# A change to a kernel

A Trainium2 kernel in raw Bass. Each change is traced through the code before it is run; then its result is given, and at the end why.

## The inputs

From the reference program:

~~~python
D_MODEL = 1024
BATCH = 1
SEQ = 256
DEPTH = 2
DEC_BATCH = 8
DEC_SEQ = 4
PAST_LEN = 256
PAGE_SIZE = 128
N_A_LAYERS = DEPTH // 2
N_B_LAYERS = DEPTH - N_A_LAYERS
GDN_DK = 128
GDN_DV = 128
GDN_HEADS = D_MODEL // GDN_DK
GDN_QK = GDN_HEADS * GDN_DK
GDN_VW = GDN_HEADS * GDN_DV
GDN_CONV_CH = 2 * GDN_QK + GDN_VW
GDN_IN = GDN_CONV_CH + GDN_VW + 2 * GDN_HEADS
CONV_W = 4
GDN_CHUNK = 64
DIFF_HEADS = 8
DIFF_DH = D_MODEL // (2 * DIFF_HEADS)
ROPE_THETA = 10000.0
Q_BLOCK = 128
N_GROUPS = 4
EXP_PER_GROUP = 8
N_EXPERTS = N_GROUPS * EXP_PER_GROUP
D_FF_EXPERT = 512
TOP_K = 2
MOE_BLOCK = 128
EPS = 1e-6
kernel_name = 'yoco_gdn_diffattn_hmoe_step'
F32 = jnp.float32
~~~

The reference program's inputs, by name, type and shape:

~~~text
x_prompt: float32 [1, 256, 1024]
x_sample: float32 [8, 4, 1024]
state_delta: float32 [1, 8, 8, 128, 128]
state_conv: float32 [1, 8, 3, 3072]
cache_k: float32 [20, 128, 8, 128]
cache_v: float32 [20, 128, 8, 128]
page_table: int32 [8, 2]
norm_a: float32 [1, 1024]
w_in_a: float32 [1, 1024, 4112]
conv_w_a: float32 [1, 4, 3072]
a_log: float32 [1, 8]
dt_bias: float32 [1, 8]
onorm_a: float32 [1, 128]
w_out_a: float32 [1, 1024, 1024]
kv_norm: float32 [1024]
w_kv: float32 [1024, 2048]
norm_b: float32 [1, 1024]
w_q_b: float32 [1, 1024, 1024]
lam_b: float32 [1, 4, 64]
subln_b: float32 [1, 128]
w_out_b: float32 [1, 1024, 1024]
norm_m: float32 [2, 1024]
w_rg: float32 [2, 1024, 4]
b_rg: float32 [2, 4]
w_re: float32 [2, 1024, 32]
b_re: float32 [2, 32]
w_gate_e: float32 [2, 32, 1024, 512]
w_up_e: float32 [2, 32, 1024, 512]
w_down_e: float32 [2, 32, 512, 1024]
final_norm: float32 [1024]
~~~

## The kernel

This version passes the check below. Parts that the changes do not touch are left out, as marked.

~~~python
import math
from contextlib import ExitStack
import numpy as np
import concourse.bass as bass
from concourse import mybir
F32 = mybir.dt.float32
U32 = mybir.dt.uint32
I32 = mybir.dt.int32
ACT = mybir.ActivationFunctionType
ALU = mybir.AluOpType
AX = mybir.AxisListType
D_MODEL = 1024
SEQ = 256
DEC_BATCH = 8
DEC_SEQ = 4
# ... lines 16 to 32 left out
T_DEC = DEC_BATCH * DEC_SEQ
T_ALL = SEQ + T_DEC
TILE_ROWS = [128, 128, T_DEC]
TOK_TILES = len(TILE_ROWS)
KT = D_MODEL // 128
# ... lines 38 to 47 left out
def shape_constants():
# ... lines 49 to 51 left out
    c["ones"] = np.ones((128, 128))
# ... lines 53 to 65 left out
CW_COLS = SEQ + CONV_W - 1 + DEC_BATCH * (DEC_SEQ + CONV_W - 1)
DEC0 = SEQ + CONV_W - 1
DEC_STRIDE = DEC_SEQ + CONV_W - 1
# ... lines 69 to 72 left out
def gdn_constants():
    c = {}
    p = np.arange(128)
    same = (p[:, None] // DEC_SEQ) == (p[None, :] // DEC_SEQ)
# ... lines 77 to 82 left out
    c["dec_seq"] = (p[:, None] // DEC_SEQ) == np.arange(DEC_BATCH)[None, :]
# ... lines 84 to 90 left out
    for x, name in enumerate(("sel_w", "sel_q")):
        picks = [(tok == 16 * w + lane % 16) & (lane % 32 // 16 == x) & (lane // 32 == lane % 16 // DEC_SEQ) for w in range(2)]
        c[name] = np.stack([np.tile(v, (1, 4 if x == 0 else 1)) for v in picks], 1)
    c["row_seq"] = (lane % T_DEC) // DEC_SEQ == 2 * (lane // T_DEC) + np.arange(2)[None, :]
    return c
DELTA_ONLY = ("upto", "floor", "dec_same", "dec_seq", "levels", "rep", "sel_w", "sel_q", "row_seq")
def gdn_phase(nc, m):
    ctx, sems = ExitStack(), []
    with ctx:
        def sb(name, shape, dt=F32):
            return ctx.enter_context(nc.sbuf_tensor(f"gdn_{name}", shape, dt))
# ... lines 102 to 104 left out
        NT, rows, H = TOK_TILES, TILE_ROWS, HEADS
        at = [slice(128 * t, 128 * t + rows[t]) for t in range(NT)]
        resid, ident, ones = m["resid"], m["ident"], m["ones"]
# ... lines 108 to 119 left out
        cin = early(2, 3, CW_COLS)
# ... lines 121 to 140 left out
        rdiag = Sn.rearrange("p a b c -> p (a b c)")[:, D_MODEL:D_MODEL + T_ALL]
# ... lines 142 to 145 left out
        gain = sb("gain", [128, KT])
# ... lines 147 to 179 left out
        small = sb("small", [128, 1 + H // 2])
        c = sb("consts", [128, m["gdn_width"]])
        start, own = 0, {}
        for name, cols in m["gdn_cols"].items():
            own[name] = c[:, start:start + cols]
            start += cols
        upto, floor, dec_same, dec_seq = own["upto"], own["floor"], own["dec_same"], own["dec_seq"]
        levels = own["levels"].rearrange("p (n i) -> p n i", n=LEVELS)
# ... lines 188 to 199 stand in the diff
            "ends_T ends_kept kd_kept ends_stored Sd_in Sn_decayed uB_made Sn_made Sn_kept S_stored wout_in part_made part_kept out_made out_kept v").split()}
        w_in = m["w_in_a"][0].rearrange("(p t) n -> p t n", t=KT)
        heads_of = [w_in[:, :, j * D_MODEL:(j + 1) * D_MODEL] for j in range(4)]
        slot_in = [s["q_in"], s["k_in"], s["v_in"], s["z_in"]]
        st_conv = m["state_conv"][0].rearrange("b j c -> (b j) c").rearrange("r (s c) -> r s c", s=3)
        cv_w = m["conv_w_a"][0].rearrange("j (s c) -> j s c", s=3)
        st_delta = m["state_delta"][0].rearrange("b h k v -> k h b v")
        out_delta = m["sd_sample"][0].rearrange("b h k v -> k h b v")
# ... lines 208 to 211 left out
        def WQ_prompt(a, x):
            return WQ[:, a, SEQ * x:SEQ * x + SEQ]
        def WQ_dec(a):
            return WQ[:, a, 2 * SEQ:].rearrange("p (w x c) -> p w x c", w=2, x=2)
# ... lines 216 to 221 left out
        def dec_cols(a, j):
            return cin[:, a, j, DEC0:].rearrange("p (b c) -> p b c", c=DEC_STRIDE)
# ... lines 224 to 229 left out
        def _(sp):
            def load(p, j):
                if p:
                    sp.wait_ge(s["proj"], 8 * (p - 1) + (4 + j if j < 3 else 8))
# ... lines 234 to 245 left out
            def load_decays(p):
# ... lines 247 to 250 left out
                for x in range(2):
                    sp.dma_start(rows_b[:, x], m["decay_rows"][x:x + 1, 2 * p:2 * p + 2, :].broadcast_to([128, 2, T_ALL])).then_inc(s["rows_in"], 16)
            def store_ends(p):
                sp.wait_ge(s["ends_kept"], 2 * p + 2)
                sp.dma_start(out_conv_p[:, :, 256 * p:256 * p + 256], ends_tok[0:3]).then_inc(s["ends_stored"], 16)
                sp.dma_start(out_conv[:, :, 256 * p:256 * p + 256], ends_tok[3:27]).then_inc(s["ends_stored"], 16)
            def store_states(p):
                sp.wait_ge(s["S2_kept"], 2 * p + 2)
                sp.dma_start(out_delta_p[:, 2 * p:2 * p + 2, :], S2[:, :, :]).then_inc(s["S_stored"], 16)
                sp.wait_ge(s["Sn_kept"], 4 * p + 4)
# ... lines 261 to 270 stand in the diff
            sp.dma_start(ab_bias[:, 0, :], m["a_log"][0:1, :].broadcast_to([128, H])).then_inc(s["ab_in"], 16)
            sp.dma_start(ab_bias[:, 1, :], m["dt_bias"][0:1, :].broadcast_to([128, H])).then_inc(s["ab_in"], 16)
            load_rows(0)
            load(0, 2)
            sp.dma_start(c[:], m["consts_dram"][:, m["width"]:]).then_inc(s["own_in"], 16)
            load(0, 3)
            sp.dma_start(onorm[:], m["onorm_a"].rearrange("a v -> v a")).then_inc(s["onorm_in"], 16)
            load_states(0)
# ... lines 279 to 283 left out
            sp.dma_start(m["consts"][:, 256:], m["consts_dram"][:, 256:m["width"]]).then_inc(s["consts_in"], 16)
# ... lines 285 to 289 left out
            for p in range(PAIRS):
# ... lines 291 to 299 left out
                if p == PAIRS - 2:
                    sp.wait_ge(s["proj"], 8 * PAIRS)
# ... lines 302 to 315 left out
            sp.wait_ge(s["consts_in"], 16)
        @block.gpsimd
        def _(pool):
            P = nc.gpsimd
            for a in range(2):
                P.memset(cin[:, a, :, 0:CONV_W - 1], 0.0).then_inc(s["prior_kept"], 1)
            pool.wait_ge(s["own_in"], 16)
            def tails(p):
                if p:
                    pool.wait_ge(s["ends_T"], 2 * p)
                for a in range(2):
                    pool.wait_ge(s["proj_kept"], 12 * p + 6 * a + 6)
                    pool.wait_ge(s["rows_kept"], 2 * p + 2)
                    P.tensor_copy(ends[:, a, :, 0:3], cin[:, a, :, SEQ:SEQ + 3]).then_inc(s["ends_copied"], 1)
                    for j in range(3):
                        P.tensor_copy(ends[:, a, j, 3:27].rearrange("p (b c) -> p b c", c=3), dec_cols(a, j)[:, :, DEC_SEQ:]).then_inc(s["ends_copied"], 1)
            def decay(p, a):
# ... lines 333 to 336 left out
                P.tensor_tensor(Sn[:, a], Sd[:, a], eLast[:, 2:, 2 * p + a:2 * p + a + 1].broadcast_to([128, DEC_BATCH, DK]), ALU.mult).then_inc(s["Sn_decayed"], 1)
            def spread(p, a):
# ... lines 339 to 341 left out
                P.tensor_tensor(uB[:, a], u[:, a, 2, :].unsqueeze(1).broadcast_to([128, 2, DK]),
                                row_seq.unsqueeze(2).broadcast_to([128, 2, DK]), ALU.mult).then_inc(s["uB_made"], 1)
            tails(0)
            for p in range(PAIRS):
                more = p + 1 < PAIRS
                decay(p, 0)
                decay(p, 1)
                if more:
                    tails(p + 1)
                for a in range(2):
                    spread(p, a)
        @block.scalar
# ... lines 354 to 359 stand in the diff
                r = rows[t]
                act.wait_ge((s["x_in0"], s["x_in1"], s["x_in2"])[t], 16)
                if t:
                    act.wait_ge(s["squares"], t + 1)
                A.activation(sq[0:r, :], resid[0:r, t, :], ACT.Square, accum_out=ss[0:r, t:t + 1]).then_inc(s["squares"], 1)
            act.wait_ge(s["squares"], NT + 1)
            A.activation(ss[:, :], ss[:, :], ACT.Sqrt, scale=1.0 / D_MODEL, bias=small[:, 0:1]).then_inc(s["roots"], 1)
            def evacuate(p, i):
                a, j = UNITS[i]
                act.wait_ge(s["proj"], 8 * p + i + 1)
                src = PB[i % 2]
                if j < 3:
                    if p:
                        act.wait_ge(s["conv_done"], 6 * (p - 1) + 3 * a + j + 1)
                        act.wait_ge(s["ends_copied"], 8 * (p - 1) + 4 * a + 4)
                    A.copy(cin[:, a, j, 3:3 + SEQ], src[:, 0:SEQ]).then_inc(s["proj_kept"], 1)
                    A.copy(dec_cols(a, j)[:, :, 3:], src[:, SEQ:T_ALL].rearrange("p (b c) -> p b c", c=DEC_SEQ)).then_inc(s["proj_kept"], 1)
                else:
                    A.copy(ozT[:, 2 * p + a, :], src[:, 0:T_ALL]).then_inc(s["z_kept"], 1)
# ... lines 379 to 382 left out
            def silu_qkv(p, a):
# ... lines 384 to 386 left out
                A.activation(qkv[:, a, :, 0:SEQ], acc[:, a, :, 0:SEQ], ACT.Silu).then_inc(s["silued"], 1)
                A.activation(qkv[:, a, :, SEQ:].rearrange("p s (b c) -> p s b c", c=DEC_SEQ),
                             acc[:, a, :, DEC0:].rearrange("p s (b c) -> p s b c", c=DEC_STRIDE)[:, :, :, 0:DEC_SEQ], ACT.Silu).then_inc(s["silued"], 1)
            def logs(p):
                for a in range(2):
                    for j in range(2):
                        act.wait_ge(s["sums2"], 4 * p + 2 * a + j + 1)
                        A.activation(rn[:, a, j, :], PB[j][:, 0:T_ALL], ACT.Ln, bias=small[:, 0:1]).then_inc(s["logs2"], 1)
# ... lines 395 to 400 left out
            def roots(p):
# ... lines 402 to 418 left out
            def turned(p):
# ... lines 420 to 430 left out
                for a in range(2):
                    h = 2 * p + a
                    kt, vt = CB[0][0:T_DEC, 256 * a:256 * a + 128], CB[0][0:T_DEC, 256 * a + 128:256 * a + 256]
                    for dst, src, by in ((vb, vt, beta), (kg, kt, beG), (kd, kt, eL)):
                        A.activation(dst[0:T_DEC, a, 2, :], src, ACT.Copy, scale=by[0:T_DEC, 2, h:h + 1]).then_inc(s["kv_kept"], 1)
            def keep_Y(p, n, a):
# ... lines 437 to 439 left out
                elif p:
                    act.wait_ge(s["TU_made"], 12 * p)
                A.copy(Y[:, a], YB[a][:, 0:256].rearrange("p (t i) -> p t i", t=2)).then_inc(s["Y_kept"], 1)
                if n == 1:
                    A.copy(Y2[:, a, :], YB[a][0:T_DEC, 256:288]).then_inc(s["Y_kept"], 1)
            def keep_ends(p):
                for a in range(2):
                    act.wait_ge(s["ends_T"], 2 * p + a + 1)
                    if p and a == 0:
# ... lines 449 to 455 stand in the diff
            A.activation(gt[:], gt[:], ACT.Exp).then_inc(s["exp_out"], 1)
            A.activation(beta[:], beta[:], ACT.Exp).then_inc(s["exp_out"], 1)
            A.activation(ab_bias[:, 0, :], ab_bias[:, 0, :], ACT.Exp).then_inc(s["exp_out"], 1)
            evacuate(0, 2)
            act.wait_ge(s["soft_in"], 1)
            A.activation(gt[:], gt[:], ACT.Ln).then_inc(s["soft_out"], 1)
            evacuate(0, 3)
            evacuate(0, 4)
# ... lines 464 to 467 left out
            for i in range(5, 8):
                evacuate(0, i)
# ... lines 470 to 472 left out
            evacuate(1, 0)
            logs(0)
            roots(0)
            decays(0)
            evacuate(1, 1)
            for p in range(PAIRS):
# ... lines 479 to 481 left out
                if more:
                    for place in ("kv", "KQ"):
                        if place in done:
                            evacuate(p + 1, done[place])
                for n in range(1, LEVELS):
# ... lines 487 to 490 left out
                    if more and n in done:
                        evacuate(p + 1, done[n])
                if p:
                    silu_z(p)
                if more:
                    silu_qkv(p + 1, 0)
                    evacuate(p + 1, 6)
                    silu_qkv(p + 1, 1)
                    A.activation(small[:, 1 + p:2 + p], small[:, 0:1], ACT.Ln).then_inc(s["warm"], 1)
                    evacuate(p + 1, 7)
                    logs(p + 1)
                head_logs(p)
                if more:
                    roots(p + 1)
# ... lines 505 to 507 left out
        def _(dve):
            V = nc.vector
            n_links = [0]
            def link(ins):
                n_links[0] += 1
                ins.then_inc(s["v"], 1)
                dve.wait_ge(s["v"], n_links[0])
            V.memset(idle, 0.0).then_inc(s["idle_set"], 1)
            link(V.memset(small[:], EPS))
            V.memset(ss[:], 1.0).then_inc(s["squares"], 1)
# ... lines 518 to 520 left out
            dve.wait_ge(s["gain_in"], 16)
            dve.wait_ge(s["ident_in"], 16)
            for t in range(NT):
                for j in range(2):
                    dve.wait_ge(s["xT_made"], 2 * t + (j + 1 if t < 2 else 2))
                    bank, w = (PB, NB, YB)[t], rows[t]
                    V.tensor_tensor(xT[:, 4 * j:4 * j + 4, at[t]], bank[j][:, 0:4 * w].rearrange("p (k r) -> p k r", k=4),
                                    gain[:, 4 * j:4 * j + 4].unsqueeze(2).broadcast_to([128, 4, w]), ALU.mult).then_inc(s["xT_kept"], 1)
            dve.wait_ge(s["roots"], 1)
            link(V.reciprocal(ss[:, :], ss[:, :]))
            for t in range(NT):
                r = rows[t]
# ... lines 533 to 541 stand in the diff
                r = rows[t]
                link(V.tensor_copy(ab[0:r, t, :], NB[0][0:r, 16 * t:16 * t + 16]))
            def all_tiles(x):
                return x.unsqueeze(1).broadcast_to([128, NT, H])
            link(V.tensor_scalar(beta[:], ab[:, :, 0:H], -1.0, None, ALU.mult))
            link(V.tensor_tensor(g[:], ab[:, :, H:], all_tiles(ab_bias[:, 1, :]), ALU.add))
            link(V.tensor_scalar(gt2[:], g[:], -1.0, None, ALU.mult))
            V.tensor_tensor(gt[:], gt2[:], g[:], ALU.min).then_inc(s["exp_in"], 1)
            link(V.tensor_scalar(g[:], g[:], 0.0, None, ALU.max))
            dve.wait_ge(s["exp_out"], 3)
            V.tensor_scalar(gt[:], gt[:], 1.0, None, ALU.add).then_inc(s["soft_in"], 1)
            link(V.tensor_scalar(beta[:], beta[:], 1.0, None, ALU.add))
            link(V.reciprocal(beta[:], beta[:]))
            dve.wait_ge(s["soft_out"], 1)
            dve.wait_ge(s["own_in"], 16)
            dve.wait_ge(s["onorm_in"], 16)
# ... lines 558 to 560 left out
            V.tensor_tensor(decg[:], g[0:T_DEC, 2, :].unsqueeze(1).broadcast_to([T_DEC, DEC_BATCH, H]),
                            dec_seq[0:T_DEC, :].unsqueeze(2).broadcast_to([T_DEC, DEC_BATCH, H]), ALU.mult).then_inc(s["gates_made"], 1)
            def conv_rows(p):
# ... lines 564 to 569 left out
                for a in range(2):
                    ins = V.tensor_copy(cin[:, a, :, DEC0:].rearrange("p s (b c) -> p s b c", c=DEC_STRIDE)[:, :, :, 0:3],
                                        v[:, a, :, 0:24].rearrange("p s (b c) -> p s b c", c=3))
                    ins.then_inc(s["rows_kept"], 1) if a else None
            def conv(p, i):
                a, j = UNITS[i]
                dve.wait_ge(s["rows_kept"], 2 * p + 2)
                dve.wait_ge(s["proj_kept"], 12 * p + 2 * i + 2)
                if p:
                    dve.wait_ge(s["silued"], 4 * (p - 1) + 2 * a + 2)
                for tap in range(CONV_W):
                    src = cin[:, a, j, tap:tap + ACC_COLS]
# ... lines 582 to 586 left out
            def squares(p, a):
# ... lines 588 to 606 left out
            def product(p, a):
# ... lines 608 to 611 left out
                V.tensor_tensor(KQD[:, a], NB[a][:, :].rearrange("p (t x i) -> p t x i", t=2, x=2),
                                D[:, a, 0:256].rearrange("p (t i) -> p t i", t=2).unsqueeze(2).broadcast_to([128, 2, 2, 128]), ALU.mult).then_inc(s["kqd_made"], 1)
# ... lines 614 to 617 left out
                link(V.tensor_tensor(M[:, 0, a], KQD[:, a, :, 0, :], levels[:, 0, :].unsqueeze(1).broadcast_to([128, 2, 128]), ALU.mult))
                V.tensor_tensor(TU[:, a, :, 1, :], ident[:, :].unsqueeze(1).broadcast_to([128, 2, 128]), M[:, 0, a], ALU.subtract).then_inc(s["lev_made"], 1)
            def dec_product(p):
# ... lines 621 to 624 left out
                link(V.tensor_tensor(KQD2[:], CB[1][0:T_DEC, 0:4 * T_DEC].rearrange("p (a x i) -> p a x i", a=2, x=2),
                                     D[0:T_DEC, :, 256:].unsqueeze(2).broadcast_to([T_DEC, 2, 2, T_DEC]), ALU.mult))
                for n in range(2):
                    last = V.tensor_tensor(M2[:, :, n, :], KQD2[:, :, 0, :], levels[0:T_DEC, n, 0:T_DEC].unsqueeze(1).broadcast_to([T_DEC, 2, T_DEC]), ALU.mult)
                link(last)
                V.tensor_tensor(TU2[:, :, 1, :], ident[0:T_DEC, 0:T_DEC].unsqueeze(1).broadcast_to([T_DEC, 2, T_DEC]), M2[:, :, 0, :], ALU.subtract).then_inc(s["lev_made"], 1)
            def mask(p, n):
# ... lines 632 to 635 left out
                V.tensor_tensor(M[:, n % 2].rearrange("p a t i -> p (a t) i"), KQD[:, :, :, 0, :].rearrange("p a t i -> p (a t) i"),
                                levels[:, n, :].unsqueeze(1).broadcast_to([128, 4, 128]), ALU.mult).then_inc(s["masked"], 1)
# ... lines 638 to 647 left out
            def update(p, n, a):
                dve.wait_ge(s["TU_made"], 12 * p + 2 * (n - 1) + a + 1)
                if n < LEVELS - 1:
                    t_part = part(TU[:, a, :, 0, :], n, 0)
                    V.tensor_tensor(t_part, t_part, packed(CB[a][:, 0:128], n), ALU.subtract).then_inc(s["TU_kept"], 1)
                u_part = part(TU[:, a, :, 1, :], n, 1)
                V.tensor_tensor(u_part, u_part, packed(CB[a][:, 128:256], n), ALU.subtract).then_inc(s["TU_kept"], 1)
                if n == 1:
                    V.tensor_tensor(TU2[:, a], TU2[:, a], CB[a][0:T_DEC, 256:320].rearrange("p (x i) -> p x i", x=2), ALU.subtract).then_inc(s["TU_kept"], 1)
            def partial(i):
# ... lines 658 to 660 left out
                V.tensor_tensor(half, half, PB[i % 2][:, :], ALU.add).then_inc(s["part_kept"], 1)
# ... lines 662 to 664 left out
            dve.wait_ge(s["sums_made"], 1)
# ... lines 666 to 679 left out
            squares(0, 0)
            squares(0, 1)
            normed(0)
            decays(0)
            for p in range(PAIRS):
# ... lines 685 to 695 left out
                for a in range(2):
# ... lines 697 to 699 left out
                    V.tensor_tensor(WQ_prompt(a, 1), kbq[:, a, 1, 0:SEQ], eGB[:, a, 0:SEQ], ALU.mult)
                    V.tensor_tensor(WQ_dec(a)[:, :, 1, :], kbq[:, a, 1, SEQ:].rearrange("p (w c) -> p w c", w=2),
                                    eGB[:, a, SEQ:].rearrange("p (w c) -> p w c", w=2), ALU.mult).then_inc(s["WQ_made"], 1)
                for n in range(1, LEVELS):
# ... lines 704 to 709 left out
                    elif not more and n % 2 == 0:
                        partial(n // 2 - 1)
                for a in range(2):
                    dve.wait_ge(s["W_made"], 2 * p + a + 1)
                    V.tensor_scalar(WQ_dec(a)[:, :, 0, :], NB[a][:, SEQ:T_ALL].rearrange("p (w c) -> p w c", w=2), -1.0, None, ALU.mult)
                    V.tensor_scalar(WQ_prompt(a, 0), NB[a][:, 0:SEQ], -1.0, None, ALU.mult).then_inc(s["W_kept"], 1)
                    dve.wait_ge(s["u0_made"], 2 * p + a + 1)
                    V.tensor_copy(u[:, a, 0, :], YB[a][:, 0:128]).then_inc(s["u_kept"], 1)
                for a in range(2):
# ... lines 719 to 721 left out
                    V.tensor_copy(S1[:, a, :], CB[a][:, 0:128]).then_inc(s["S1_kept"], 1)
# ... lines 723 to 728 left out
                if more:
                    squares(p + 1, 0)
                for a in range(2):
# ... lines 732 to 734 left out
                    V.tensor_copy(oT[:, a, :], CB[a][:, 0:T_ALL]).then_inc(s["oT_kept"], 1)
                    dve.wait_ge(s["oT_kept"], 2 * p + a + 1)
                    V.tensor_tensor(o2[:, a, :], oT[:, a, :], oT[:, a, :], ALU.mult).then_inc(s["o2_made"], 1)
                if more:
                    squares(p + 1, 1)
# ... lines 740 to 745 left out
                for j in range(4):
                    bank = (NB + CB)[j]
# ... lines 748 to 753 left out
            for t in range(2):
                for j in range(2):
                    dve.wait_ge(s["out_made"], 2 * t + j + 1)
                    bank = (YB[0], YB[1], CB[0], PB[1])[2 * t + j]
# ... lines 758 to 760 left out
            for c in range(4):
                cols = resid[0:T_DEC, 2, 256 * c:256 * c + 256]
                V.tensor_tensor(cols, cols, PB[0][32 * c:32 * c + 32, 0:256], ALU.add).then_inc(s["out_kept"], 1)
            dve.wait_ge(s["out_kept"], 8)
        @block.tensor
        def _(pe):
            T = nc.tensor
            def keep_busy(count):
                for _ in range(count):
                    T.matmul(CB[1][:, 0:128], idle[:, :], idle[:, :], start=True, stop=True)
            pe.wait_ge(s["idle_set"], 1)
            keep_busy(12)
            pe.wait_ge(s["ident_in"], 16)
            for t in range(NT):
                r = rows[t]
                pe.wait_ge((s["x_in0"], s["x_in1"], s["x_in2"])[t], 16)
                xv = resid[0:r, t, :].rearrange("p (c k) -> p k c", k=KT)
                bank = (PB, NB, YB)[t]
                for k in range(KT):
                    last = T.transpose(bank[k // 4][:, r * (k % 4):r * (k % 4) + r], xv[:, k, :], ident[0:r, 0:r])
# ... lines 781 to 795 stand in the diff
                    if p and (i or p > 1):
                        pe.wait_ge(s["logs2"], 4 * p)
                    elif p:
                        pe.wait_ge(s["z_kept"], 1)
                    if i > 1:
                        pe.wait_ge(s["proj_kept"], 12 * p + 2 * min(i - 1, 6))
                for k in range(lo, hi):
# ... lines 803 to 808 stand in the diff
                    for j in range(3):
                        last = T.transpose(NB[1][:, 28 * (3 * a + j):28 * (3 * a + j) + 28], st_in[0:28, j, 128 * a:128 * a + 128], ident[0:28, 0:28])
                last.then_inc(s["st_T"], 1)
            def norm_sums(p, a):
                pe.wait_ge(s["squares2"], 2 * p + a + 1)
                for j in range(2):
                    if a:
                        pe.wait_ge(s["logs2"], 4 * p + j + 1)
                    elif p:
                        pe.wait_ge(s["z_kept"], 2 * p + j + 1)
                    elif j:
                        pe.wait_ge(s["z_kept"], 2)
                    else:
                        pe.wait_ge(s["proj_kept"], 14)
                    T.matmul(PB[j][:, 0:T_ALL], ones[:, :], qk2[:, a, j, :], start=True, stop=True).then_inc(s["sums2"], 1)
            def head_sums(p):
                for a in range(2):
                    pe.wait_ge(s["o2_made"], 2 * p + a + 1)
                    T.matmul(YB[a][:, 0:T_ALL], ones[:, :], o2[:, a, :], start=True, stop=True).then_inc(s["osum_made"], 1)
            def sample_states(p):
# ... lines 829 to 832 left out
                for a in range(2):
                    for g in range(4):
                        last = T.matmul((NB + CB)[g][:, 256 * a:256 * a + 256], kd[32 * g:32 * g + 32, a, 2, :], uB[32 * g:32 * g + 32, a], start=True, stop=True, tile_position=(32 * g, 0))
# ... lines 836 to 847 left out
            def fill(p, place, quarters=(0, 1)):
                if p + 1 < PAIRS:
                    for _ in range(len(quarters) * HALVES[min(p, 1)].get(place, 0)):
                        i, quarter = divmod(given[p + 1], 4)
                        project(p + 1, i, 2 * quarter, 2 * quarter + 2)
                        given[p + 1] += 1
            def share(i, half):
                return out_part(i, range(3 * half, 3 * half + 3), PB[i % 2], half == 0, half == 1 and i < 3)
            def chain(p):
# ... lines 857 to 875 left out
                for a in range(2):
                    T.transpose(CB[0][0:T_DEC, 256 * a:256 * a + 128], kT[:, a, at[2]], ident[:, :])
                    last = T.transpose(CB[0][0:T_DEC, 256 * a + 128:256 * a + 256], qkv[:, a, 2, at[2]], ident[:, :])
                last.then_inc(s["kv_T"], 1)
                for a in range(2):
                    last = T.matmul(CB[1][0:T_DEC, 64 * a:64 * a + 64].rearrange("p (x i) -> p x i", x=2), kT[:, a, at[2]], kbq[:, a, :, at[2]], start=True, stop=True)
# ... lines 882 to 890 left out
                for n in range(1, LEVELS):
# ... lines 892 to 918 left out
                    if not more:
# ... lines 920 to 924 left out
                        elif n == 2:
                            pe.wait_ge(s["oz_made"], PAIRS - 1)
                        elif n == 5:
# ... lines 928 to 931 left out
                    for a in range(2):
# ... lines 933 to 935 left out
                        for t in range(2):
                            if n < LEVELS - 1:
                                T.matmul(packed(CB[a][:, 0:128], n)[:, t], TU[:, a, t, 1, :], part(Y[:, a], n, 0)[:, t], start=True, stop=True)
                            last = T.matmul(packed(CB[a][:, 128:256], n)[:, t], Y[:, a, t, :], part(TU[:, a, :, 1, :], n, 1)[:, t], start=True, stop=True)
                        if n == 1:
                            T.matmul(CB[a][0:T_DEC, 256:288], TU2[:, a, 1, :], Y2[:, a, :], start=True, stop=True)
                            last = T.matmul(CB[a][0:T_DEC, 288:320], Y2[:, a, :], TU2[:, a, 1, :], start=True, stop=True)
# ... lines 943 to 955 left out
                for a in range(2):
                    pe.wait_ge(s["W_kept"], 2 * p + a + 1)
                    for b in range(DEC_BATCH):
                        w, g = divmod(b, 4)
                        last = T.matmul(NB[a][32 * g:32 * g + 32, 128 * w:128 * w + 128], WQ[:, a, 2 * SEQ + 32 * w:2 * SEQ + 32 * w + 32], Sd[:, a, b, :], start=True, stop=True, tile_position=(0, 32 * g))
                    last.then_inc(s["ws_made"], 1)
                    pe.wait_ge(s["u_kept"], 6 * p + a + 1)
                    T.matmul(CB[a][:, 0:128], kd[:, a, 0, :], u[:, a, 0, :], start=True, stop=True).then_inc(s["S1_made"], 1)
# ... lines 964 to 979 left out
                for a in range(2):
                    T.matmul(CB[a][:, at[0]], u[:, a, 0, :], KQD[:, a, 0, 1, :], start=True, stop=True)
                    pe.wait_ge(s["u_kept"], 6 * p + 2 + 2 * a + 2)
                    T.matmul(CB[a][:, at[1]], u[:, a, 1, :], KQD[:, a, 1, 1, :], start=True, stop=False)
                    T.matmul(CB[a][:, at[1]], S1[:, a, :], WQ_prompt(a, 1)[:, at[1]], start=False, stop=True)
                    T.matmul(CB[a][:, at[2]], u[0:T_DEC, a, 2, :], KQD2[:, a, 1, :], start=True, stop=False)
                    T.matmul(CB[a][:, at[2]], ws_tok[:, a, 0, :], sel_q[:, 0, :], start=False, stop=False)
                    T.matmul(CB[a][:, at[2]], ws_tok[:, a, 1, :], sel_q[:, 1, :], start=False, stop=True).then_inc(s["o_made"], 1)
# ... lines 988 to 992 left out
                    sample_states(p)
                    norm_sums(q, 1)
                    head_sums(p)
                    fill(q, "norm")
                else:
                    head_sums(p)
                    sample_states(p)
# ... lines 1000 to 1010 stand in the diff
                if t < 2:
                    project(0, 2, 4 * t, 4 * t + 4)
            last.then_inc(s["ab_made"], 1)
            conv_rows(0)
            project(0, 3)
            project(0, 4)
            pe.wait_ge(s["gates_made"], 1)
            for t in range(NT):
                r = rows[t]
                T.matmul(NB[0][0:r, 128 + 8 * t:136 + 8 * t], upto[0:r, at[t]], g[0:r, t, :], start=True, stop=True)
                T.matmul(NB[0][0:r, 152 + 8 * t:160 + 8 * t], ones[:, :] if t < 2 else dec_same[0:r, :], g[0:r, t, :], start=True, stop=True)
            T.matmul(NB[0][:, 192:256], ones[0:T_DEC, :], decg[:, :, :].rearrange("p b h -> p (b h)"), start=True, stop=True).then_inc(s["sums_made"], 1)
            project(0, 5)
# ... lines 1024 to 1028 left out
            project(0, 6)
            project(0, 7)
            project(1, 0)
            for a in range(2):
                norm_sums(0, a)
            for i in range(1, AHEAD):
                project(1, i)
# ... lines 1036 to 1038 left out
            for i in range(5):
                bank = (YB[0], YB[1], CB[0], PB[1], PB[0])[i]
                out_part(i, range(H - 2, H), bank, i < 3, True).then_inc(s["out_made"], 1)
            for _ in range(14):
                T.matmul(CB[1][:, 0:128], ident[:, :], ones[:, :], start=True, stop=True)
# ... lines 1044 to 1047 left out
SCORES = 128 + 256
S_STEPS = 5
P_STEPS = 10
def attn_constants():
# ... lines 1052 to 1054 left out
    pos = np.stack([p, 128 + p, PAST_LEN + p % DEC_SEQ], 1).astype(np.float32)
# ... lines 1056 to 1063 left out
    kb, kq = np.arange(T_DEC) // DEC_SEQ, np.arange(T_DEC) % DEC_SEQ
# ... lines 1065 to 1073 left out
def attn_phase(nc, m):
    ctx, sems = ExitStack(), []
    with ctx:
        def sb(name, shape, dt=F32):
            return ctx.enter_context(nc.sbuf_tensor(f"at_{name}", shape, dt))
# ... lines 1079 to 1081 left out
        NT, rows, H = TOK_TILES, TILE_ROWS, HEADS
        at = [slice(128 * t, 128 * t + rows[t]) for t in range(NT)]
        resid, ident, ones = m["resid"], m["ident"], m["ones"]
# ... lines 1085 to 1123 left out
        s = {n: sem(n) for n in (
            "squares roots inverse turns_made xT_made xT_kept lam_in lam_out kv_made kv_kept rotated q_rotated stored "
# ... lines 1126 to 1190 left out
        def _(act):
            A = nc.scalar
            act.wait_ge(s["squares"], 1)
            for t in range(NT):
                r = rows[t]
                A.activation(sq[0:r, :], resid[0:r, t, :], ACT.Square, accum_out=ss[0:r, t:t + 1]).then_inc(s["squares"], 1)
                act.wait_ge(s["squares"], t + 2)
            A.activation(rstd[:, :], ss[:, :], ACT.Sqrt, scale=1.0 / D_MODEL, bias=m["eps"][:, 0:1]).then_inc(s["roots"], 1)
# ... lines 1199 to 1227 left out
            def head_exp(i, u):
                act.wait_ge(s["sc_kept"], 2 * i + u + 1)
                for t in range(2):
                    for c in range(2):
                        lo = SCORES * c + 128 * t
                        n = 128 * (t + 1)
                        A.activation(Pu[:, u, lo:lo + n], Pu[:, u, lo:lo + n], ACT.Exp, bias=mxu[:, u, 2 * t + c:2 * t + c + 1],
# ... lines 1235 to 1280 left out
        def _(dve):
            V = nc.vector
            st = {"n": 0}
            def link(ins):
                st["n"] += 1
                ins.then_inc(s["v"], 1)
                dve.wait_ge(s["v"], st["n"])
            V.memset(ss[:], 1.0).then_inc(s["squares"], 1)
            dve.wait_ge(m["attn_in"], 16 * 5)
            for x in range(2):
                for t in range(NT):
                    for j in range(2 if t < 2 else 1):
                        dve.wait_ge(s["xT_made"], 2 * t + j + 1)
                        w = 4 if t < 2 else KT
                        V.tensor_tensor(XK[:, x, 4 * j:4 * j + w, at[t]], B[2 * t + j][:, 0:w * rows[t]].rearrange("p (k r) -> p k r", k=w),
                                        gains[:, x, 4 * j:4 * j + w].unsqueeze(2).broadcast_to([128, w, rows[t]]), ALU.mult).then_inc(s["xT_kept"], 1)
# ... lines 1297 to 1300 left out
            dve.wait_ge(s["roots"], 1)
            V.reciprocal(rstd[:, :], rstd[:, :]).then_inc(s["inverse"], 1)
            dve.wait_ge(s["inverse"], 1)
            for a, b in ((cosr, m["cos"]), (sinr, m["sin"])):
                V.tensor_tensor(a[:], b, rstd[:, :].unsqueeze(2).broadcast_to([128, NT, DH // 2]), ALU.mult).then_inc(s["turns_made"], 1)
# ... lines 1306 to 1311 left out
            def rotate(half, dst, bank, t, lane):
# ... lines 1313 to 1315 left out
                c, sn = (a[0:r, t, :].unsqueeze(1).broadcast_to([r, G, DH // 2]) for a in (cosr, sinr))
# ... lines 1317 to 1347 left out
            for c in range(2):
                for h in range(H):
                    V.tensor_copy(QB[64 * c:64 * c + 64, :, h, 16 * c + 4 * (h % 4):16 * c + 4 * (h % 4) + 4],
                                  qTd[64 * c:64 * c + 64, h, :].rearrange("p (b q) -> p b q", q=DEC_SEQ)).then_inc(s["QB_made"], 1)
# ... lines 1352 to 1378 left out
            def sample_out(pair):
                dve.wait_ge(s["od_T"], pair + 1)
                for b in range(2):
                    for f in range(2):
                        base, lo = 64 * b + 48 * f + 12, 16 * (b * f)
                        own = S_bank[:, lo:lo + 496].rearrange("p (j r) -> p j r", j=4)[:, :, base - lo:base - lo + DEC_SEQ]
                        first = 8 * pair + (SEQ + DEC_SEQ * b)
                        V.tensor_copy(oT[:, 4 * f:4 * f + 4, first:first + DEC_SEQ], own).then_inc(s["od_kept"], 1)
            def scores(i, u):
# ... lines 1388 to 1391 left out
                link(V.tensor_tensor(v, BB[u][:, :, 0:SCORES], m["causal"][:, :].unsqueeze(1).broadcast_to([128, 2, SCORES]), ALU.add))
# ... lines 1393 to 1431 left out
            V.tensor_tensor(rot2[:, 0:256].rearrange("p (h r) -> p h r", h=H), oT[:, :, SEQ:], oT[:, :, SEQ:], ALU.mult).then_inc(s["od_sq"], 1)
            dve.wait_ge(s["od_root"], 1)
            link(V.reciprocal(rot[:, 0:256], rot[:, 0:256]))
            V.scalar_tensor_tensor(oT[:, :, SEQ:], rot[:, 0:256].rearrange("p (h r) -> p h r", h=H), subln[:, 0:1], oT[:, :, SEQ:], ALU.mult, ALU.mult).then_inc(s["od_done"], 1)
# ... lines 1436 to 1438 left out
            for t in range(2):
                v = o_t[:, t, :].rearrange("p (h e) -> p h e", h=H)
                V.tensor_tensor(v, v, o_ss[:, t, :].unsqueeze(2).broadcast_to([128, H, 128]), ALU.mult).then_inc(s["on_made"], 1)
# ... lines 1442 to 1450 left out
        def _(pe):
            T = nc.tensor
            for t in range(NT):
                xv = resid[0:rows[t], t, :].rearrange("p (c k) -> p k c", k=KT)
                for k in range(KT):
                    bank, col = (B[2 * t + k // 4], 128 * (k % 4)) if t < 2 else (B[4], T_DEC * k)
                    last = T.transpose(bank[:, col:col + rows[t]], xv[:, k, :], ident[0:rows[t], 0:rows[t]])
                    if k % 4 == 3 and t < 2 or k == KT - 1:
                        last.then_inc(s["xT_made"], 1)
            def project(half, j):
                pe.wait_ge(slot_in[3 * half + j], 16)
                for t in range(2):
                    if half:
                        pe.wait_ge((s["rotated"], s["kv_kept"], s["q_rotated"])[j], t + 1)
                    elif j < 2:
                        pe.wait_ge(s["xT_kept"], ((2, 4), (5, 10))[j][t])
                    bank = (kbanks, vbanks, qbanks)[j][t]
                    for k in range(KT):
                        last = T.matmul(bank[:, :], XK[:, 0 if j < 2 else 1, k, at[t]], wslot[3 * half + j][:, k, :], start=(k == 0), stop=(k == KT - 1))
                    last.then_inc(s["kv_made"], 1)
# ... lines 1471 to 1482 left out
            for j in range(3):
                project(0, j)
            project_samples(0)
            project(1, 0)
            project_samples(1)
            project(1, 2)
# ... lines 1489 to 1494 left out
            project(1, 1)
            def keep_busy(bank, col, count):
                for _ in range(count):
                    T.matmul(bank[:, col:col + 128], ident[:, :], ones[:, :], start=True, stop=True)
# ... lines 1499 to 1563 left out
            def weights_turned(i, u):
                pe.wait_ge(s["pa_made"], 2 * i + u + 1)
                for j, lo in enumerate((0, 128, 256)):
                    last = T.transpose(BB[u][:, 1, 128 * j:128 * j + 128], Pu[:, u, lo:lo + 128], ident[:, :])
# ... lines 1568 to 1587 left out
            for i in range(STEPS):
# ... lines 1589 to 1595 left out
                else:
                    keep_busy(B[5], 0, 8)
# ... lines 1598 to 1603 left out
                else:
                    keep_busy(B[5], 0, 8)
# ... lines 1606 to 1618 left out
            T.matmul(S_bank[:, 0:256], ones[:, :], rot2[:, 0:256], start=True, stop=True).then_inc(s["od_sum"], 1)
            keep_busy(B[1], 0, 20)
# ... lines 1621 to 1639 left out
            keep_busy(B[1], 0, 14)
    nc.clear_and_free_semaphores(sems)
    nc.all_engine_barrier(sem_only=True)
def moe_phase(nc, m, layer):
    ctx, sems = ExitStack(), []
    with ctx:
        def sb(name, shape, dt=F32):
            return ctx.enter_context(nc.sbuf_tensor(f"moe{layer}_{name}", shape, dt))
# ... lines 1648 to 1652 left out
        NT, rows = TOK_TILES, TILE_ROWS
        at = [slice(128 * t, 128 * t + rows[t]) for t in range(NT)]
        resid, ident, ones = m["resid"], m["ident"], m["ones"]
# ... lines 1656 to 1737 left out
        s = {n: sem(n) for n in (
            "squares ss_cleared tail_cleared roots inverse normed xn_stored xT_made xT_kept folded logits_made logits_kept gdiff gexped tdiff texped hots ranked "
# ... lines 1740 to 1824 left out
        def _(pool):
            P = nc.gpsimd
            pool.wait_ge(m["router_in"][layer], 16 * 5)
            P.tensor_tensor(w_router[:, :, :], w_router[:, :, :], norm_T[:, :].unsqueeze(2).broadcast_to([128, KT, N_GROUPS + N_EXPERTS]), ALU.mult).then_inc(s["folded"], 1)
# ... lines 1829 to 1857 left out
        def _(act):
            A = nc.scalar
            act.wait_ge(s["ss_cleared"], 1)
            for t in range(NT):
                r = rows[t]
                A.activation(xn[0:r, t, :], resid[0:r, t, :], ACT.Square, accum_out=ss[0:r, t:t + 1]).then_inc(s["squares"], 1)
            act.wait_ge(s["squares"], NT)
            A.activation(rstd[:, :], ss[:, :], ACT.Sqrt, scale=1.0 / D_MODEL, bias=m["eps"][:, 0:1]).then_inc(s["roots"], 1)
# ... lines 1866 to 1909 left out
        def _(dve):
            V = nc.vector
            n = [0]
            def link(ins):
                n[0] += 1
                ins.then_inc(s["v"], 1)
                dve.wait_ge(s["v"], n[0])
            V.memset(ss[:], 1.0).then_inc(s["ss_cleared"], 1)
            link(V.memset(logits[:], 0.0))
            for t in range(NT):
                for j in range(2):
                    dve.wait_ge(s["xT_made"], 2 * t + (j + 1 if t < 2 else 2))
                    V.tensor_copy(xrT[:, 4 * j:4 * j + 4, at[t]], ps_xT[t][:, j, :, 0:rows[t]]).then_inc(s["xT_kept"], 1)
            link(V.tensor_scalar(low, m["lanes"][:, 0:SLOTS], BELOW, None, ALU.add))
            dve.wait_ge(s["roots"], 1)
# ... lines 1925 to 1933 left out
            def bc(a, k):
                return a.unsqueeze(2).broadcast_to([128, NT, k])
            def over_tiles(a, k):
                return a.unsqueeze(1).broadcast_to([128, NT, k])
# ... lines 1938 to 1943 left out
            link(V.tensor_tensor(masked[:].rearrange("p t (g e) -> p t g e", g=N_GROUPS), le.rearrange("p t (g e) -> p t g e", g=N_GROUPS),
                                 gpick[:].unsqueeze(3).broadcast_to([128, NT, N_GROUPS, EXP_PER_GROUP]), ALU.add))
# ... lines 1946 to 1968 left out
            link(V.tensor_tensor(ktmp[:], oneh[:], lane[:].unsqueeze(1).broadcast_to([128, TOP_K, NT, N_EXPERTS]), ALU.mult))
# ... lines 1970 to 1983 left out
            link(V.tensor_tensor(gcol[:], colhot[:], gate[:].unsqueeze(3).broadcast_to([128, TOP_K, NT, MAIN_GROUPS]), ALU.mult))
            def by_expert(a):
                return a.unsqueeze(1).unsqueeze(1).broadcast_to([128, TOP_K, NT, N_EXPERTS])
            def bk(a, w):
                return a.unsqueeze(3).broadcast_to([128, TOP_K, NT, w])
            def overflow():
                V.tensor_scalar(nover[:], counts[:], float(SLOTS), None, ALU.is_gt)
                link(V.tensor_tensor(ktmp[:], oneh[:], rank[:].unsqueeze(1).broadcast_to([128, TOP_K, NT, N_EXPERTS]), ALU.mult))
# ... lines 1992 to 2001 left out
                link(V.tensor_tensor(oge[:], bk(opos[:], OVER_GROUPS + 1), m["block_starts"][:, :].unsqueeze(1).unsqueeze(1).broadcast_to([128, TOP_K, NT, OVER_GROUPS + 1]), ALU.is_ge))
# ... lines 2003 to 2013 left out
                V.tensor_tensor(obf[:], cend[0:1, :].unsqueeze(1).broadcast_to([1, 2 * OVER_GROUPS, N_EXPERTS]),
                                m["block_no"][0:1, :].unsqueeze(2).broadcast_to([1, 2 * OVER_GROUPS, N_EXPERTS]), ALU.is_le)
# ... lines 2016 to 2022 left out
            def rows_kept(g, made=s["gx_T"]):
                dve.wait_ge(made, g + 1)
                V.tensor_tensor(xgT[:, 0:4, :], ps_x[:, 0], norm_T[:, 0:4].unsqueeze(2).broadcast_to([128, 4, 128]), ALU.mult).then_inc(s["gx0_kept"], 1)
# ... lines 2026 to 2110 left out
        def _(pe):
            T = nc.tensor
            def transposes(t):
                xv = resid[0:rows[t], t, :].rearrange("p (c k) -> p k c", k=KT)
                for k in range(KT):
                    last = T.transpose(ps_xT[t][:, k // 4, k % 4, 0:rows[t]], xv[:, k, :], ident[0:rows[t], 0:rows[t]])
                    if k % 4 == 3:
                        last.then_inc(s["xT_made"], 1)
            def router(t):
                pe.wait_ge(s["xT_kept"], 2 * t + 2)
# ... lines 2121 to 2129 left out
            def keep_busy(count):
                for _ in range(count):
                    T.matmul(ps_gate[:, 0:128], ident[:, :], ones[:, :], start=True, stop=True)
            pe.wait_ge(s["xT_kept"], 2 * NT)
            keep_busy(26)
            pe.wait_ge(s["hots"], 1)
            T.matmul(ps_rank, m["before"][:, :], both[:], start=True, stop=False)
            T.matmul(ps_rank[:, 1, :], ones[:, :], both[:, 0, :], start=False, stop=False)
            T.matmul(ps_rank[:, 2, :], ones[:, :], both[:, 0, :], start=False, stop=False)
            T.matmul(ps_rank[:, 2, :], ones[:, :], both[:, 1, :], start=False, stop=True).then_inc(s["ranked"], 1)
# ... lines 2140 to 2328 left out
def final_phase(nc, m):
    ctx, sems = ExitStack(), []
    with ctx:
# ... lines 2332 to 2334 left out
        NT, rows = TOK_TILES, TILE_ROWS
# ... lines 2336 to 2338 left out
        cleared, squares, mean_made, roots, inverse, norm_in, normed, stored = (sem(n) for n in (
# ... lines 2340 to 2342 left out
        def _(sp):
            sp.dma_start(norm_b[:], m["final_norm"].rearrange("(a d) -> a d", a=1).broadcast_to([128, D_MODEL])).then_inc(norm_in, 16)
# ... lines 2345 to 2350 left out
        def _(act):
            act.wait_ge(cleared, 1)
            for t in range(NT):
                r = rows[t]
                nc.scalar.activation(sq[0:r, :], m["resid"][0:r, t, :], ACT.Square, accum_out=ss[0:r, t:t + 1]).then_inc(squares, 1)
                act.wait_ge(squares, t + 1)
            act.wait_ge(mean_made, 1)
            nc.scalar.activation(ss[:, :], ss[:, :], ACT.Sqrt).then_inc(roots, 1)
        @block.vector
        def _(dve):
            nc.vector.memset(ss[:], 1.0).then_inc(cleared, 1)
            dve.wait_ge(squares, NT)
            nc.vector.tensor_scalar(ss[:, :], ss[:, :], 1.0 / D_MODEL, EPS, ALU.mult, ALU.add).then_inc(mean_made, 1)
            dve.wait_ge(roots, 1)
# ... lines 2365 to 2373 left out
def decoder_step(nc, m, shapes):
    m["xn_dram"] = nc.dram_tensor("xn_rows", (T_ALL, D_MODEL), F32, kind="Internal").ap()
    m["decay_rows"] = nc.dram_tensor("decay_rows", (2, HEADS, T_ALL), F32, kind="Internal").ap()
    with ExitStack() as ctx:
        def sb(name, shape):
            return ctx.enter_context(nc.sbuf_tensor(name, shape, F32))
# ... lines 2380 to 2389 left out
        m["consts"] = nc.alloc_sbuf_tensor_at("consts", [128, width], F32, offset=consts_at)
# ... lines 2391 to 2427 left out
        def router_inputs(eng, layer):
# ... lines 2429 to 2432 left out
            eng.dma_start(m["b_router"][:, 0:N_GROUPS], m["b_rg"][layer:layer + 1, :].broadcast_to([128, N_GROUPS])).then_inc(done, 16)
            eng.dma_start(m["b_router"][:, N_GROUPS:], m["b_re"][layer:layer + 1, :].broadcast_to([128, N_EXPERTS])).then_inc(done, 16)
        def attn_inputs(eng):
# ... lines 2436 to 2438 left out
            eng.dma_start(m["lam_in"].rearrange("p a d -> p (a d)"), m["lam_b"].rearrange("a l d -> a (l d)").broadcast_to([128, 4 * DH])).then_inc(done, 16)
# ... lines 2440 to 2479 left out
~~~

## The check

Each version is built for the chip and then run in the instruction-level simulator with its race detector on. The run must end, and the outputs must be finite and agree with the reference within bounds. A version can fail by a data race, a semaphore race, a deadlock, NaN or inf, wrong values, a read of memory that it has not written, or a refusal by the build. The simulator fills memory that was never written with NaN and refuses most reads of bytes that still belong to an earlier tile.

## Change 1, to the kernel above

~~~diff
--- before.py
+++ after.py
@@ -188,12 +188,13 @@
         rep, row_seq = own["rep"], own["row_seq"]
         sel_w = own["sel_w"].rearrange("p (w i) -> p w i", w=2)
         sel_q = own["sel_q"].rearrange("p (w i) -> p w i", w=2)
+        rB = sb("rB", [128, T_ALL])
         ozT = nc.alloc_sbuf_tensor_at("gdn_ozT", [128, H, T_ALL], F32, offset=m["phase_end"] - 4 * H * T_ALL - 32)
         assert nc.sbuf_base <= m["phase_end"] - 4 * H * T_ALL - 32
         B = [ctx.enter_context(nc.psum_tensor(f"gdn_bank{i}", [128, 512], F32)) for i in range(8)]
         PB, NB, YB, CB = B[0:2], B[2:4], B[4:6], B[6:8]
         s = {n: sem(n) for n in (
-            "idle_set warm x_in0 x_in1 x_in2 ident_in gain_in consts_in own_in onorm_in ab_in squares roots diag_made rstd_made xT_made xT_kept xT_scaled ab_made exp_in exp_out soft_in soft_out gates_made sums_made "
+            "idle_set warm x_in0 x_in1 x_in2 ident_in gain_in consts_in own_in onorm_in ab_in squares roots diag_made rstd_made xT_made xT_kept raw_half xT_scaled ab_made exp_in exp_out soft_in soft_out gates_made sums_made "
             "decays_in decays_out q_in k_in v_in z_in st_loaded st_T proj proj_kept z_kept prior_kept rows_kept ends_copied conv_done silued squares2 sums2 logs2 roots2 kT_made "
             "rows_T rows_T_kept rows_stored rows_in eGB_made D_in D_made kb_made kv_T kv_kept KQ_made kqd_made lev_made masked T1_made TU_kept Y_made Y_kept TU_made "
             "WQ_made W_made W_kept u0_made u_kept ws_made ws_kept S1_made S1_kept u2_made o_made oT_kept o2_made S2_made S2_kept osum_made olog oroot zs_made oz_made "
@@ -261,10 +262,8 @@
                 for a in range(2):
                     sp.dma_start(out_delta[:, 2 * p + a], Sn[:, a]).then_inc(s["S_stored"], 16)
             sp.dma_start(resid[0:128, 0, :], m["x_prompt"][0, at[0], :]).then_inc(s["x_in0"], 16)
-            sp.dma_start(m["consts"][:, 0:256], m["consts_dram"][:, 0:256]).then_inc(s["ident_in"], 16)
             sp.dma_start(resid[0:128, 1, :], m["x_prompt"][0, at[1], :]).then_inc(s["x_in1"], 16)
             sp.dma_start(resid[0:T_DEC, 2, :], m["x_sample"].rearrange("b l d -> (b l) d")).then_inc(s["x_in2"], 16)
-            sp.dma_start(gain[:, :], m["norm_a"][0].rearrange("(p t) -> p t", t=KT)).then_inc(s["gain_in"], 16)
             load(0, 0)
             load(0, 1)
             sp.dma_start(w_ab[:], w_in[:, :, CONV_CH + D_MODEL:GDN_IN]).then_inc(s["ab_in"], 16)
@@ -354,6 +353,8 @@
         def _(act):
             A = nc.scalar
             act.wait_ge(s["squares"], 1)
+            act.dma_start(m["consts"][:, 0:256], m["consts_dram"][:, 0:256]).then_inc(s["ident_in"], 16)
+            act.dma_start(gain[:, :], m["norm_a"][0].rearrange("(p t) -> p t", t=KT)).then_inc(s["gain_in"], 16)
             A.activation(sq[:, 0:1], small[:, 0:1], ACT.Sqrt).then_inc(s["warm"], 1)
             act.wait_ge(s["warm"], 1)
             for t in range(NT):
@@ -449,7 +450,6 @@
                         act.wait_ge(s["ends_stored"], 32 * p)
                     A.copy(kd[:, a, 2, :], NB[a][:, 384:512]).then_inc(s["kd_kept"], 1)
                     A.copy(ends_tok[0:27, :, 128 * a:128 * a + 128], NB[a][0:27, 0:384].rearrange("p (s c) -> p s c", s=3)).then_inc(s["ends_kept"], 1)
-            evacuate(0, 0)
             evacuate(0, 1)
             act.wait_ge(s["exp_in"], 1)
             act.wait_ge(s["ab_in"], 48)
@@ -533,9 +533,14 @@
                 V.tensor_scalar(rdiag[0:r, at[t]], ident[0:r, 0:r], ss[0:r, t:t + 1], None, ALU.mult).then_inc(s["diag_made"], 1)
             dve.wait_ge(s["rstd_made"], 1)
             dve.wait_ge(s["xT_kept"], 6)
+            link(V.tensor_copy(rB[:], CB[0][:, 0:T_ALL]))
             for j in range(2):
                 v = xT[:, 4 * j:4 * j + 4, :]
-                V.tensor_tensor(v, v, CB[0][:, 0:T_ALL].unsqueeze(1).broadcast_to([128, 4, T_ALL]), ALU.mult).then_inc(s["xT_scaled"], 1)
+                dve.wait_ge((s["raw_half"], s["proj"])[j], 1)
+                V.tensor_tensor(v, v, rB[:].unsqueeze(1).broadcast_to([128, 4, T_ALL]), ALU.mult).then_inc(s["xT_scaled"], 1)
+            V.tensor_tensor(cin[:, 0, 0, 3:3 + SEQ], PB[0][:, 0:SEQ], rB[:, 0:SEQ], ALU.mult).then_inc(s["proj_kept"], 1)
+            V.tensor_tensor(dec_cols(0, 0)[:, :, 3:], PB[0][:, SEQ:T_ALL].rearrange("p (b c) -> p b c", c=DEC_SEQ),
+                            rB[:, SEQ:].rearrange("p (b c) -> p b c", c=DEC_SEQ), ALU.mult).then_inc(s["proj_kept"], 1)
             dve.wait_ge(s["ab_made"], 1)
             dve.wait_ge(s["ab_in"], 48)
             for t in range(NT):
@@ -781,15 +786,17 @@
                     if k % 4 == 3:
                         last.then_inc(s["xT_made"], 1)
                 keep_busy((4, 3, 6)[t])
-            pe.wait_ge(s["diag_made"], NT)
-            for t in range(NT):
-                r = rows[t]
-                last = T.matmul(CB[0][:, at[t]], ones[0:r, :], rdiag[0:r, at[t]], start=True, stop=True)
-            last.then_inc(s["rstd_made"], 1)
-            keep_busy(6)
+            def spread_rstd():
+                pe.wait_ge(s["diag_made"], NT)
+                for t in range(NT):
+                    r = rows[t]
+                    last = T.matmul(CB[0][:, at[t]], ones[0:r, :], rdiag[0:r, at[t]], start=True, stop=True)
+                last.then_inc(s["rstd_made"], 1)
             def project(p, i, lo=0, hi=KT):
                 a, j = UNITS[i]
                 if p == 0 and i == 0:
+                    pe.wait_ge(s["xT_kept"], 5 if lo == 0 else 6)
+                elif p == 0 and i == 1:
                     pe.wait_ge(s["xT_scaled"], 1 if lo == 0 else 2)
                 if lo == 0:
                     pe.wait_ge(slot_in[j], 16 * p + 16)
@@ -803,6 +810,7 @@
                     last = T.matmul(PB[i % 2][:, 0:T_ALL], w4[:, j, k, 128 * a:128 * a + 128], xT[:, k, :], start=(k == 0), stop=(k == KT - 1))
                 if hi == KT:
                     last.then_inc(s["proj"], 1)
+                return last
             def conv_rows(p):
                 pe.wait_ge(s["st_loaded"], 32 * p + 32)
                 for a in range(2):
@@ -1000,11 +1008,12 @@
                     pe.wait_ge(s["part_kept"], 3)
                     share(4, 0)
                     share(4, 1)
-            project(0, 0, 0, 4)
+            project(0, 0, 0, 4).then_inc(s["raw_half"], 1)
+            spread_rstd()
             project(0, 0, 4, 8)
-            project(0, 1)
+            project(0, 1, 0, 4)
+            project(0, 1, 4, 8)
             pe.wait_ge(s["ab_in"], 48)
-            pe.wait_ge(s["xT_kept"], 4)
             for t in range(NT):
                 for k in range(KT):
                     last = T.matmul(NB[0][0:rows[t], 16 * t:16 * t + 16], xT[:, k, at[t]], w_ab[:, k, :], start=(k == 0), stop=(k == KT - 1))
~~~

### Trace

1. The hunks in order.
   - Hunk 1 adds the SBUF tensor `rB` [128, 288] and the semaphore `raw_half`.
   - Hunks 2 and 3 move the DMAs of `consts[:, 0:256]` and `gain` from the SP queue to the ACT queue. `ident_in` and `gain_in` stay.
   - Hunk 4 removes `evacuate(0, 0)` from ScalarE.
   - Hunk 5 makes VectorE copy `CB[0]` to `rB`, scale the two halves of `xT` behind `raw_half` and `proj`, and evacuate unit 0 from `PB[0]` into `cin` with two increments of `proj_kept`.
   - Hunk 6 turns the rstd broadcast into `spread_rstd()`, drops `keep_busy(6)`, and lets unit 0 wait on `xT_kept` while unit 1 waits on `xT_scaled`.
   - Hunk 7 returns `last`.
   - Hunk 8 reorders the first projections and drops the `xT_kept` 4 wait.

2. Space. `rB` adds 1152 bytes per partition. The assertion on `nc.sbuf_base` guards the total, which cannot be formed because most allocations are left out. The growth is small.

3. Moved DMAs. ScalarE first waits `squares` 1, which comes from `V.memset(ss[:], 1.0)`. That memset follows only memsets on VectorE, one of them the linked memset of `small`. It needs neither the identity nor the gain, so no cycle arises. PE and VectorE still wait `ident_in` 16, and VectorE waits `gain_in` 16. Each has one DMA of 16. A DMA issued from ACT is HWDGE and a plain copy is legal there.

4. Does raw unit 0 read finished data? VectorE increments `xT_kept` in the order (t0,j0), (t0,j1), (t1,j0), (t1,j1), (t2,j0), (t2,j1). Value 5 means that k = 0..3 are written for all three tiles. Value 6 means all of k. `project(0, 0, 0, 4)` waits 5 and `project(0, 0, 4, 8)` waits 6, which matches. `PB[0]` earlier held the t = 0, k = 0..3 transposes, read by the instruction behind increment 1, so overwriting it is ordered.

5. Is `xT` scaled too early under the raw matmuls? The j = 0 scaling waits `raw_half` 1, carried by the k = 3 matmul. Matmuls complete in program order, so k = 0..3 have been read. The j = 1 scaling waits `proj` 1, carried by the k = 7 matmul. Both write-after-read pairs are ordered. `project(0,0,0,4)` has `hi` = 4, so its last matmul carries only `raw_half`.

6. `spread_rstd` between the two halves of the group. It writes `CB[0]` while the open accumulation group sits in `PB[0]`. The zero region of a first matmul is its own bank, so the partial sum survives. The three outputs in `CB[0]` are disjoint, complete groups. VectorE reads `CB[0]` after `rstd_made`, and PE then works in `PB`. The copy to `rB` goes through `link`, so the later reads of `rB` have their semaphore wait. One PSUM input and one SBUF input per evacuation is legal, with fp32 output.

7. Deadlock test. VectorE makes the diagonals before it waits for `rstd_made`, and PE needs only `diag_made` 3 to produce it. VectorE then needs `raw_half` 1, already issued before `spread_rstd`, and `proj` 1, which needs only `xT_kept` 6 beyond the weights. PE's unit 1 needs `xT_scaled` 1 and 2, which follow. No cycle.

8. Arithmetic. The gain is applied in `xT`. Rstd belongs to a token, which is the output column, so multiplying the product by `rB` gives the same value. The decode columns use the same slices as `evacuate`. The gate matmuls come after unit 1's `xT_scaled` 2, so the removed `xT_kept` 4 wait is covered, and `NB[0]` was read by then.

9. Who now increments `proj_kept`? Before the change, the shown increments come from ScalarE through `evacuate`, in queue order. Now the first two come from VectorE, in the two `tensor_tensor` instructions that read `PB[0]`. ScalarE's next ones are in `evacuate(0, 1)`, whose wait is `act.wait_ge(s["proj"], 8 * p + i + 1)`, so `proj` 2. Unit 1 is a `cin` unit: `conv` waits `2 * i + 2`, `tails` waits `6 * a + 6`, and PE's cap is `min(i - 1, 6)`, which together put the z units at 6 and 7. Its two copies therefore also add 2 to `proj_kept`.

10. Is ScalarE's pair ordered behind VectorE's pair? Chain: `proj` 2 ← unit 1's k = 7 matmul ← `xT_scaled` 2 ← VectorE's second scaling. The two evacuating instructions come after that scaling on VectorE, and neither is in the chain. `evacuate(0, 1)` has no other wait for p = 0. So the four increments come from two engines with nothing ordering the pairs.

11. Who waits on it? Before unit 2, PE executes `pe.wait_ge(s["proj_kept"], 12 * p + 2 * min(i - 1, 6))`, which is `proj_kept` 2. It is meant to free `PB[0]` for `project(0, 2, 0, 4)`. Value 2 can be met by VectorE's pair, by ScalarE's pair, or by one of each. In the latter cases the matmul starts writing `PB[0]` while VectorE may still be reading it. Does another wait protect it? Between them PE waits `ab_in` 48, which is DMA only. The t = 0 gate matmuls wait on nothing from VectorE. `ab_made` goes the other way. The wait stays ambiguous.

12. How likely is the bad order in time? VectorE's evacuation is 256 columns plus 32, starting right after `xT_scaled` 2, while ScalarE must first see four more matmuls of 288 columns. VectorE probably arrives first, so the numbers would probably be right in one run. The missing order is present on every schedule.

13. Other users. `conv(0, 0)` waits `proj_kept` 2, which has the same two possible sources. ScalarE's later units come after `exp_in` 1, which VectorE increments after its pair, so from `evacuate(0, 2)` on the counts are ordered. The total per pair stays 12.

14. Weighing. Waits, banks, scaling and halves close. The one fault is `proj_kept` incremented by two unordered engines under a wait for 2. Its data consequence is a possible conflict on `PB[0]`, only on an unlucky schedule. The forecast is that the race detector objects to the semaphore first. The remaining doubt is whether it accepts the order seen in the simulated timing.

Verdict before the run: it fails with a semaphore race (chance of passing: 19 in 100).

### Result

The version failed with a semaphore race.

~~~text
SemaphoreRace: Activation (I-321) increments semaphore 184:gdn_proj_kept from 2 to 3 and is not ordered after PE (I-1968)'s wait for it >= 2, which can be met by DVE (I-907) (incremented it to 1), DVE (I-908) (incremented it to 2) and also by DVE (I-907) (incremented it to 1) and this update: on hardware the wait may pass after either.
~~~

## Trying a fix

Steps 10 and 11 found it: DVE's I-907 and I-908 are the unit 0 evacuations, I-321 is Activation's from `evacuate(0, 1)`, and I-1968 is PE's wait for 2. ScalarE must wait for `proj_kept` 2 first; that orders its increments behind the counted ones.

~~~diff
--- before.py
+++ after.py
@@ -451,4 +451,5 @@
                     A.copy(kd[:, a, 2, :], NB[a][:, 384:512]).then_inc(s["kd_kept"], 1)
                     A.copy(ends_tok[0:27, :, 128 * a:128 * a + 128], NB[a][0:27, 0:384].rearrange("p (s c) -> p s c", s=3)).then_inc(s["ends_kept"], 1)
+            act.wait_ge(s["proj_kept"], 2)
             evacuate(0, 1)
             act.wait_ge(s["exp_in"], 1)
~~~

Until ScalarE passes the new wait only VectorE increments `proj_kept`, so 1 and 2 are its pair and 3 and 4 are ScalarE's. PE's wait then protects `PB[0]`. VectorE's pair needs `raw_half`, `proj` 1 and `rstd_made`, none of them from `evacuate(0, 1)`, so no cycle arises. Counts and space stay the same. The remaining risk is a second fault behind the first, such as an ordering of `CB[0]` or `cin` that rests on left-out lines. Chance of passing: 88 in 100.

The patched version passed the check.

The pass confirms that the wait in front of `evacuate(0, 1)` orders the increments and brings no deadlock; the patched version was not run on a chip. It cures the fault and gives up only the overlap of VectorE's unit 0 evacuation with ScalarE's unit 1 copies. "ScalarE must wait for `proj_kept` 2 first" is too strong: by the printed lines PE could instead wait for 4 before unit 2, which counts both pairs and so protects `PB[0]`. No run tested that, nor whether the check would then accept the wait for 2 left in `conv(0, 0)`.

## Why change 1 failed

The rule is that of the check, stated in its message: a counted wait must not be reachable through different increments. An increment left out of the count is safe behind the wait or behind the increments that it counted. In the passing kernel `evacuate(0, 0)` preceded `evacuate(0, 1)` on ScalarE's strict FIFO queue.

On a chip an early pass would let a matmul write `PB[0]` during VectorE's read, which the Trainium skill's PSUM page calls a collision with wrong data. VectorE would have to lag behind unit 1's last four matmuls, a ScalarE copy and PE's eight gate matmuls of t = 0; not run.

The trace in hindsight. The forecast was right, by the real cause. Steps 10 and 11 decided it.

Step 13 is false in "`conv(0, 0)` waits `proj_kept` 2, which has the same two possible sources". VectorE reaches any `conv` after `soft_out` 1, which ScalarE issues behind `evacuate(0, 1)` and `evacuate(0, 2)`, so VectorE's pair and both of ScalarE's are already in and the count is at least 6.

The result settles the doubt left in step 14: the detector rejects the missing order even though the simulated order was the intended one, VectorE to 1 and 2, then ScalarE to 3. The patched version makes that order a required one and passes. Step 9 inferred the order of `UNITS`, a left-out line, from printed waits.

To carry over. When a change moves the first increments of a shared counting semaphore to another engine, check that the old engine's next increment is ordered behind them, or behind each wait that counts only them; otherwise a wait for the small count can be met by a mixture, and the buffer it frees may still be being read.
